# A change to a kernel

A Trainium2 kernel in raw Bass. Each change is traced through the code before it is run; then its result is given, and at the end why.

## The inputs

From the reference program:

~~~python
D_MODEL = 2048
BATCH = 1
SEQ = 256
DEPTH = 1
BRANCH_WIDTH = 1024
N_BRANCH = 3
GLA_HEADS = 4
GLA_DK = 128
GLA_DV = 256
GLA_RANK = 16
GLA_TAU = 16.0
GLA_CHUNK = 64
SWA_Q_HEADS = 16
SWA_KV_HEADS = 2
SWA_HEAD_DIM = 64
SWA_WINDOW = 128
MOBA_HEADS = 8
MOBA_HEAD_DIM = 128
MOBA_BLOCK = 256
MOBA_TOPK = 3
MOBA_Q_CHUNK = 16
DEEPNORM_ALPHA = (2 * DEPTH) ** 0.25
DEEPNORM_BETA = (8 * DEPTH) ** -0.25
LN_EPS = 1e-5
RMS_EPS = 1e-6
IN_SPLITS = (
    GLA_HEADS * GLA_DK, GLA_HEADS * GLA_DK, GLA_HEADS * GLA_DV, GLA_RANK, BRANCH_WIDTH,
    SWA_Q_HEADS * SWA_HEAD_DIM, SWA_KV_HEADS * SWA_HEAD_DIM, SWA_KV_HEADS * SWA_HEAD_DIM, BRANCH_WIDTH,
    MOBA_HEADS * MOBA_HEAD_DIM, MOBA_HEADS * MOBA_HEAD_DIM, MOBA_HEADS * MOBA_HEAD_DIM, BRANCH_WIDTH,
    N_BRANCH * D_MODEL,
)
VALUE_SEGMENTS = (2, 7, 11)
D_IN = sum(IN_SPLITS)
_first_inputs = first_inputs
_narrow_inputs = first_inputs
MIX_WIDTH = D_MODEL
CONV_CH = MIX_WIDTH // 2
CONV_GROUPS = 8
CHUNK = 64
def setup_inputs(seed=0):
    out = dict(first_inputs(seed))
    for name, value in second_inputs(seed + 1).items():
        if name != "x":
            out[name + "_2"] = value
    for name, value in third_inputs(seed + 2).items():
        if name != "x":
            out[name + "_3"] = value
    return out
def setup_inputs(seed=0):
    import zlib
    import numpy as np
    out = dict(_drawn_inputs(seed))
    spreads = {}
    factors = {'swa_sinks': 3.647, 'b_i_3': 6.288}
    for name, (base, spread) in spreads.items():
        noise = np.random.default_rng([zlib.crc32(name.encode()), seed]).standard_normal(out[name].shape)
        drawn = base * np.exp(spread * noise) if base else spread * noise
        out[name] = __import__('jax').numpy.asarray(drawn.astype(out[name].dtype))
    for name, factor in factors.items():
        out[name] = (out[name] * factor).astype(out[name].dtype)
    return out
~~~

## The kernel

This version passes the check below. Parts that the changes do not touch are left out, as marked.

~~~python
import math
from contextlib import ExitStack, contextmanager
import concourse.bass as bass
from concourse import mybir
import numpy as np
F32 = mybir.dt.float32
F32R = mybir.dt.float32r
I32 = mybir.dt.int32
ALU = mybir.AluOpType
ACT = mybir.ActivationFunctionType
AX = mybir.AxisListType.X
ds = bass.ds
P = 128
S = 256
D = 2048
KT = D // P
# ... lines 17 to 24 left out
G_H, G_RANK, G_TAU = 4, 16, 16.0
# ... lines 26 to 54 left out
R_DWW, R_DWB, R_CLG, R_CLB = 0, 31, 32, 33
R_SCW = 34
R_GLAB = R_SCW + SHORT_W * 3
R_MNG, R_CNG, R_GLAG = R_GLAB + 1, R_GLAB + 2, R_GLAB + 3
R_CM = R_GLAG + 1
T_GDNW = 2
R_ALL = 64
# ... lines 62 to 69 left out
MIXED = (0, 1, 2, 6, 7, 3, 4, 5)
MIXED2 = (4, 5, 0, 1, 2, 3, 6, 7)
# ... lines 72 to 77 stand in the diff
    LEFT = (116, 120, 122, 124, 126, 128, 130, 132, 134, 136, 138, 141)
    VALUES = (121, 123, 137, 139)
# ... lines 80 to 90 left out
class Count:
    def __init__(self):
        self.n, self.i, self.per = {}, None, {}
    def now(self, sem, k=0):
# ... lines 95 to 97 left out
    def next(self, sem, k=1):
        self.now(sem, k)
        return self.now(sem)
# ... lines 101 to 162 left out
def build(nc, I, out):
    plan, widths, landed = plan_weights()
    ctx = ExitStack()
    with ctx:
        free = [-(-nc.sbuf_base // 32) * 32]
        def sb(name, shape, dt=F32, at=None):
            if at is None:
                at = free[0]
                free[0] += -(-4 * int(np.prod(shape[1:])) // 32) * 32
            return nc.alloc_sbuf_tensor_at(name, shape, dt, offset=at)
        def sem(name):
            return ctx.enter_context(nc.semaphore(name))
# ... lines 175 to 178 left out
        x_both = sb("x_both", [P, KT, 2, S], F32R)
        x_hi, x_lo = x_both[:, :, 0], x_both[:, :, 1]
        xT = sb("xT", [P, 2 * KT, S], at=xT_at)
        xtok_at = free[0]
        xtok = sb("xtok", [P, 2, D])
        xtok_r = sb("xtok_r", [P, 2, D], F32R, xtok_at)
        ln_at = free[0]
        ln_gb = sb("ln_gb", [P, 2, D])
        ln_r = sb("ln_r", [P, 2 * D], F32R, ln_at)
        ARENA = 20480
        arena_at = free[0]
        arena = sb("arena", [P, ARENA])
        arena_r = sb("arena_r", [P, ARENA], F32R, arena_at)
        def rounded(name, at, *shape):
            return sb(name, [P, *shape], F32R, arena_at + 4 * at)
        y1_hi, y1_lo = rounded("y1_hi", 10240, 24, S), rounded("y1_lo", 0, 24, S)
        m_hi, m_lo = rounded("m_hi", 16384, KT, S), rounded("m_lo", 6144, KT, S)
        y_hi, y_lo = rounded("y_hi", 4096, KT, S), rounded("y_lo", 0, KT, S)
# ... lines 197 to 204 stand in the diff
        ndist = sb("ndist", [P, 384])
        levels = sb("levels", [P, 7, P])
        colp = sb("colp", [P, 8, R_ALL])
        small_at = free[0]
        small = sb("small", [P, 512])
        small_r = sb("small_r", [P, 512], F32R, small_at)
# ... lines 211 to 215 left out
        ps = ctx.enter_context(nc.psum_tensor("ps", [P, 8, 512], F32))
        def area(at, *shape, of=arena):
            n = int(np.prod(shape))
            assert at + n <= ARENA, (at, shape)
            v = of[:, at:at + n]
            if len(shape) == 2:
                v = v.rearrange("p (a b) -> p a b", b=shape[1])
            elif len(shape) == 3:
                v = v.rearrange("p (a b c) -> p a b c", b=shape[1], c=shape[2])
            return v
        def cols(at, n):
            return small[:, at:at + n]
        eps_ln, eps_rms, one, eps_diff = cols(0, 1), cols(1, 1), cols(2, 1), cols(3, 1)
# ... lines 229 to 259 left out
        gla_mm, gla_used, gla_vec, gla_act, gla_fac, gla_y = (sem(k) for k in (
# ... lines 261 to 277 left out
        sq_ready, ss_ready, root_ready = sem("sq_ready"), sem("ss_ready"), sem("root_ready")
        lam_landed, hid_ready = sem("lam_landed"), sem("hid_ready")
        ba_landed, ba_hi_ready, ba_ready, ba_mm, ba_out = (sem(k) for k in (
# ... lines 281 to 288 stand in the diff
            "tt_ready", "t_turned", "t_ready", "vT_ready", "vb_ready"))
        vn_mm, vn_ready, vb_cut, o_low, o_high, os_act = (sem(k) for k in (
            "vn_mm", "vn_ready", "vb_cut", "o_low", "o_high", "os_act"))
        y2_done, y2_hi = sem("y2_done"), sem("y2_hi")
# ... lines 293 to 299 stand in the diff
        y1 = area(0, 24, S)
# ... lines 301 to 307 left out
        a_sq, a_rn = area(13312, 8, S), area(15360, 4, S)
        a_at = ln_gb[:, 0, 0:4 * 384].rearrange("p (h n) -> p h n", h=4)
        s_q, s_kd, s_v = area(17408, 8, S), area(19456, 2, S), area(20224, 2, P)
        s_kT, s_vT = area(2560, S), area(2816, S, of=arena_r)
# ... lines 312 to 314 left out
        gated_r = area(17408, 2, 2, TW, of=arena_r)
        AT1 = 1536
        y2 = area(0, KT, S)
# ... lines 318 to 327 left out
        c_rows_r = [conv_rows(arena_r, 0), conv_rows(ln_r, 1)]
        ba_w = area(4096, KT, 16)
# ... lines 330 to 335 stand in the diff
        c_v_r = area(8192 + 16 * S, 8, S, of=arena_r)
        d_tt, d_tt_r, d_t = area(8192, 16, P), area(8192, 16, P, of=arena_r), area(10240, 16, P)
        d_vn, d_vb = area(12288, 2, 1024), area(2048, 2, 1024)
        d_l, d_at = area(14336, 8, 384), area(17408, 8, 384)
        d_osq, c_sq = area(8192, 8, S), area(14336, 8, S)
# ... lines 341 to 347 left out
        t_ln = tiny[:, 184:216].rearrange("p (f w t c) -> p f w t c", f=2, w=2, t=2)
# ... lines 349 to 351 left out
        t_gq, t_gw = tiny[:, 216:232].rearrange("p (t c) -> p t c", t=2), tiny[:, 232:233]
# ... lines 353 to 432 left out
        half = lambda v, u: v[64 * u:64 * u + 64]
# ... lines 434 to 446 left out
        def _(sp):
# ... lines 448 to 458 left out
            def rows(c):
                return slice(c * CH * P, (c + 1) * CH * P)
# ... lines 461 to 468 left out
            def parameters(c):
# ... lines 470 to 473 left out
                for dst, src in params[5 * (c - RING):5 * (c - RING) + 5]:
                    sp.dma_start(dst, src).then_inc(par_landed, 16)
# ... lines 476 to 544 left out
        def _(pool):
# ... lines 546 to 552 left out
        def _(pe):
# ... lines 554 to 634 left out
            def project(name, kind, src=stationary(x_hi, x_lo), width=TW, side=None, unroll=False, halves=False, norm=0,
                        late=lambda t: None):
                sec = plan[name]
                for t, u, it in tiles_of(pe, sec, unroll or norm > 0 or side is not None):
                    pe.wait_ge(tile_free[u], sec.tiles[u] + it)
                    tile(kind, u, sec.chunk(u, 0), sec.more(it), sec.chunks, src, width, side=side, halves=halves,
                         normed_next=norm if t == sec.n - 1 else 0, late=late(t))
            def keep_clock(u, times):
                for i in range(times):
                    pe.matmul(ps[:, 2 * u, 0:S], ident, upper[:, 0:S], start=True, stop=True)
# ... lines 645 to 648 left out
            def turn_hidden(it):
                u = 1 - plan["gu"].u0
                pe.wait_ge(staged, turn_count("gu", 0) + it)
                for e in range(4):
                    for h in range(2):
                        o = ps[:, 2 * u + e // 2, (e % 2) * S + h * P:(e % 2) * S + (h + 1) * P]
                        last = pe.transpose(o.bitcast(F32R), p_rows_r[:, h, e * P:(e + 1) * P], ident_r[:])
# ... lines 656 to 661 stand in the diff
                sec, base = plan[name], n.now(xTp_used)
# ... lines 663 to 676 left out
            def in_parts(parts):
                n.now(y_part, 4)
                def src(c, s):
# ... lines 680 to 683 left out
            def turned_tile(name, t):
                rows = list(by_token(name, t))[1]
# ... lines 686 to 737 left out
            def attention_steps(seq):
# ... lines 739 to 744 left out
                for s in range(4 * len(seq) + (8 if late else 6)):
# ... lines 746 to 760 left out
                    if s % 4 == 1 and 0 <= g < len(seq):
# ... lines 762 to 766 left out
                        for u in range(A.outs):
                            pe.wait_ge(probs_ready, at[probs_ready] + outs(g) + u + 1)
                            for c in range(3):
                                last = pe.transpose(ps[:, 6 + u, c * P:(c + 1) * P].bitcast(F32R),
                                                    A.p_r[:, u, c * P:(c + 1) * P], ident_r[:])
# ... lines 772 to 788 left out
                        last.then_inc(o_ready, 1)
# ... lines 790 to 796 stand in the diff
                if A.kind == "mlstm":
# ... lines 798 to 812 left out
            def third_mixers():
# ... lines 814 to 834 left out
                pe.matmul(ps[:, 7, 6:12], upper[:, 0:P], t_lf[:, 1], start=False, stop=True).then_inc(forget_mm, 1)
# ... lines 836 to 896 left out
            def first_mixers():
# ... lines 898 to 901 left out
                last.then_inc(gla_mm, 1)
                for _ in range(10):
                    yield
                for lv in range(8):
                    pe.wait_ge(gla_fac, lv + 1)
                    b = 4 + 2 * (lv % 2)
                    if lv >= 2:
                        pe.wait_ge(gla_used, lv - 1)
# ... lines 910 to 918 left out
                    last.then_inc(gla_mm, 1)
                    for _ in range(3 if lv < 7 else 2):
                        yield
                pe.wait_ge(gla_fac, 9)
                pe.wait_ge(gla_used, 7)
# ... lines 924 to 928 left out
                last.then_inc(gla_mm, 1)
                yield
                yield
                pe.wait_ge(gla_used, 9)
                for g in range(2):
# ... lines 934 to 939 left out
                    last.then_inc(gla_mm, 1)
# ... lines 941 to 944 left out
                for t in range(2):
                    last = pe.transpose(ps[:, 2 * plan["bkv"].u0, t * P:(t + 1) * P].bitcast(F32R),
                                        s_vT[:, t * P:(t + 1) * P], ident_r[:])
                last.then_inc(kv_turned, 1)
# ... lines 949 to 961 stand in the diff
                    yield
            def second_mixers():
# ... lines 964 to 971 stand in the diff
                        if at == Slots.head(h) + 2:
# ... lines 973 to 989 left out
            def narrow_step(at):
# ... lines 991 to 1003 left out
                if at == Slots.CUM + 1:
                    pe.wait_ge(g_ready, 1)
# ... lines 1006 to 1021 stand in the diff
                    pe.wait_ge(dt_ready, h)
# ... lines 1023 to 1028 left out
            def head_products(h):
                pe.wait_ge(silu2_done, 3 + h // 4)
# ... lines 1031 to 1051 left out
            def turn_values(i):
                f, t = i // 2, i % 2
                b = Slots.banks((1, 2, 9, 10)[i])[2][0]
                pe.wait_ge(silu2_done, 5 + f)
# ... lines 1056 to 1061 left out
            def level_left(j):
                f, lv = Slots.LEVELS[j]
                to = Slots.banks(j)[0][0]
                if j == 0:
                    pe.wait_ge(ln2_ready, 2)
# ... lines 1067 to 1112 left out
            def by_head(b, left, right):
# ... lines 1114 to 1116 left out
                last.then_inc(vn_mm, 1)
            def output_step(at):
# ... lines 1119 to 1129 left out
                if at == 3:
# ... lines 1131 to 1136 left out
                        last = pe.matmul(o[:, P:S], d_vn[:, 1, h * P:(h + 1) * P], d_at[:, h, S:384], start=False, stop=True)
                    last.then_inc(vn_mm, 1)
# ... lines 1139 to 1151 stand in the diff
                if at == 2:
                    pe.wait_ge(vb_cut, 1)
# ... lines 1154 to 1240 left out
        def _(act):
            n = Count()
            def link(ins):
                ins.then_inc(act_order, 1)
                act.wait_ge(act_order, n.next(act_order))
# ... lines 1246 to 1281 left out
            def stage(name, t, u):
# ... lines 1283 to 1285 left out
                act.activation(list(by_token(name, t))[0], ps[:, 2 * u:2 * u + 2, :], ACT.Copy).then_inc(staged, 1)
# ... lines 1287 to 1300 left out
            def prime_hidden(name):
                for c in range(AHEAD):
                    s = (plan[name].first + c) % RING
                    act.activation(h_hi[:, s], hid[:, c * CH:(c + 1) * CH, :], ACT.Copy).then_inc(h_primed_hi, 1)
            def take_x(groups):
                for g in groups:
                    act.wait_ge(xTp_ready, n.next(xTp_ready))
# ... lines 1308 to 1321 left out
            def exp_steps(seq):
# ... lines 1323 to 1327 left out
                for s in range(4 * len(seq) + (8 if late else 6)):
                    g, u = (s - 2) // 4, (s - 2) % 4
                    if u < 2 and 0 <= g < len(seq):
# ... lines 1331 to 1335 left out
                        for t, (c0, c1) in enumerate(((0, P), (P, 384))):
# ... lines 1337 to 1341 left out
                            sums = {} if A.kind == "mlstm" else {"accum_out": rsum[e][:, k:k + 1]}
                            last = act.activation(A.p[:, u, c0:c1], A.sm[:, u, c0:c1], ACT.Exp,
                                                  bias=nmax[e][:, k:k + 1], **sums)
                        last.then_inc(exp_done, 1)
                    g = (s - 8) // 4
                    if s % 4 == 0 and 0 <= g < len(seq):
# ... lines 1348 to 1350 left out
                        for u in range(A.outs):
                            act.wait_ge(probsT_ready, at[probsT_ready] + outs(g) + u + 1)
                            act.activation(A.pT[:, u], ps[:, 6 + u, 0:384], ACT.Copy).then_inc(probsT_out, 1)
                    yield
            def third_mixers():
# ... lines 1356 to 1361 left out
                act.activation(t_ef, t_ef, ACT.Ln, bias=one).then_inc(log_ready, 1)
                act.wait_ge(lam_sum, 1)
                act.activation(lam[:, 2:4], lam[:, 0:2], ACT.Exp).then_inc(lam_exp, 1)
# ... lines 1365 to 1385 left out
                for at, _ in enumerate(exp_steps(dif.seq())):
                    if at == 20:
                        act.wait_ge(cut_ready, 1)
                        act.activation(c3_sq[:, 0:3], c3_cut[:, 0:3], ACT.Square, scale=SHRINK).then_inc(sq3_ready, 1)
# ... lines 1390 to 1392 left out
                act.activation(c3_sq[:, 3:4], c3_cut[:, 3:4], ACT.Square, scale=SHRINK).then_inc(sq3_ready, 1)
# ... lines 1394 to 1419 left out
            def hi_part3(ready, a, b):
                if ready is not None:
                    act.wait_ge(y3_ready, ready)
                act.activation(y_hi[:, a:b], y3[:, a:b], ACT.Copy).then_inc(y3_hi, 1)
            def first_mixers():
                for _ in range(3):
                    yield
                act.wait_ge(gla_vec, 1)
                link(act.activation(a_e[:, 0], a_e[:, 0], ACT.Exp))
                act.activation(a_e[:, 0], a_e[:, 0], ACT.Ln, bias=one).then_inc(gla_act, 1)
                for _ in range(6):
                    yield
                for lv in range(8):
                    act.wait_ge(gla_vec, lv + 2)
                    act.activation(a_e[:, lv % 2], a_e[:, lv % 2], ACT.Exp).then_inc(gla_act, 1)
                    for _ in range(3):
                        yield
                for _ in range(5):
                    yield
                act.wait_ge(gla_y, 1)
                act.activation(a_sq[:, 0:4], y1[:, 0:4, :], ACT.Square)
# ... lines 1441 to 1447 stand in the diff
                for p in range(5):
                    hi_part(p)
                    for _ in range((1, 5, 8, 8, 0)[p]):
# ... lines 1451 to 1453 left out
            def hi_part(p):
                if p == 0:
# ... lines 1456 to 1467 stand in the diff
            for g in range(AHEAD):
# ... lines 1469 to 1471 left out
            def at_start(t):
                taken = opening(None)
                def before(c):
                    if t == 0:
                        taken(c)
                    elif c == 6:
                        act.wait_ge(par_landed, 16 * len(params))
                        act.activation(alr_hi, alr_w, ACT.Copy).then_inc(alr_hi_ready, 1)
# ... lines 1480 to 1532 left out
            def cross_half(u):
                act.activation(f_sg[:, u], ps[:, 4 * u:4 * u + 4, S:2 * S], ACT.Copy).then_inc(cross_out, 1)
            def hidden_out(it):
                u = 1 - plan["gu"].u0
                act.wait_ge(turned, turn_count("gu", 0) + it)
                act.activation(hid[:, ds(4 * it, 4) if not isinstance(it, int) else slice(4 * it, 4 * it + 4), :],
                               ps[:, 2 * u:2 * u + 2, :].rearrange("p a (b s) -> p (a b) s", b=2), ACT.Copy).then_inc(tile_free[u], 1)
# ... lines 1540 to 1553 left out
            def ba_rounded():
                act.wait_ge(ba_landed, 16)
                act.activation(ba_hi, ba_w, ACT.Copy).then_inc(ba_hi_ready, 1)
            def conv_inputs(f, side=None):
                sec = plan[f"cvg{f}"]
                for t, u, it in tiles_of(act, sec, True):
# ... lines 1560 to 1563 left out
                    if t == 0:
                        act.activation(c_h[f][:, :, HP:HP + S], v, ACT.Copy).then_inc(tile_free[u], 1)
                    else:
                        act.activation(c_acc[:, 4 * f:4 * f + 4], v, ACT.Sigmoid).then_inc(conv_rows_ready, 1)
            def turned_conv(f):
                u = plan[f"cvg{f}"].taken(1)[0]
                def before(c):
                    if c == 3:
                        act.wait_ge(turned, turn_count(f"cvg{f}", 1))
                        act.activation(c_h[f][:, :, HP:HP + S], ps[:, 2 * u:2 * u + 2, :].rearrange("p a (c s) -> p (a c) s", c=2),
                                       ACT.Copy).then_inc(tile_free[u], 1)
                return before
            def second_mixers():
                for at in range(1000):
                    if at == Slots.GATES + 2:
                        act.wait_ge(gate_pre, 1)
                        act.activation(t_A, gdnA, ACT.Exp)
                        link(act.activation(t_e, t_e, ACT.Exp))
                        act.activation(t_e, t_e, ACT.Ln, bias=one).then_inc(gate_act, 1)
                    if at == Slots.CUM + 2:
                        act.wait_ge(g_ready, 1)
                        act.activation(t_beta, t_lb, ACT.Exp).then_inc(gate_act, 1)
# ... lines 1586 to 1595 stand in the diff
                            unit(f)
                    if at == Slots.TURN[0]:
# ... lines 1598 to 1605 left out
                    for h in range(GD_H):
                        if at == Slots.head(h) + 2:
                            act.wait_ge(dt_ready, h + 1)
                            act.activation(d_dt[:, h % 2], d_dt[:, h % 2], ACT.Exp).then_inc(dt_exp, 1)
# ... lines 1610 to 1612 left out
            def short_silu(t):
                act.wait_ge(conv2_done, t + 1)
                v = c_qkv[:, 4 * t:4 * t + 4]
                act.activation(v, v, ACT.Silu).then_inc(silu2_done, 1)
                if t < 4:
                    act.wait_ge(silu2_done, t + 1)
                    if t >= 2:
                        act.wait_ge(sums2_ready, t - 1)
                    act.activation(d_sq2[:, t % 2], v, ACT.Square).then_inc(sq2_ready, 1)
            def level_middle(j):
# ... lines 1623 to 1625 left out
                act.activation(d_xs[r].rearrange("p a b -> p (a b)"), ps[r, bank, :], ACT.Copy).then_inc(xs_ready, 1)
            def unit(f):
                act.wait_ge(kk_ready, 4 * f + 4)
                act.activation(d_tt[:, 8 * f:8 * f + 8], ident.unsqueeze(1).to_broadcast([P, 8, P]), ACT.Copy).then_inc(unit_ready, 1)
            def copy_turned(f, lv, banks):
                for e, b in enumerate(banks):
                    act.wait_ge(t_turned, Slots.turns(f, lv) - 1 + e)
                    act.activation(d_t[:, 8 * f + 4 * e:8 * f + 4 * e + 4].rearrange("p a b -> p (a b)"), ps[:, b, :],
                                   ACT.Copy).then_inc(t_ready, 1)
            def output_step(at):
                flat = lambda b: ps[:, b:b + 2, :].rearrange("p a s -> p (a s)")
                if at in (1, 3):
                    act.wait_ge(vn_mm, at)
                    act.activation(d_vn[:, at // 2], flat(4), ACT.Copy).then_inc(vn_ready, 1)
                if at == 4:
                    act.wait_ge(vn_mm, 4)
                    act.activation(y2[:, 12:16].rearrange("p a s -> p (a s)"), flat(6), ACT.Copy).then_inc(o_high, 1)
                if at == 5:
                    act.wait_ge(o_high, 1)
# ... lines 1645 to 1659 stand in the diff
            def high_part(a, b, count):
                act.wait_ge(y2_done, count)
                act.activation(y_hi[:, a:b], y2[:, a:b], ACT.Copy).then_inc(y2_hi, 1)
            def conv_norm_step(at):
                if at == 3:
                    act.wait_ge(norm_vec, 2)
                    act.activation(c_sq, c_acc, ACT.Square).then_inc(norm_act, 1)
                if at == 6:
                    act.wait_ge(norm_mm, 2)
                    act.activation(c_sq[:, 0], ps[:, 7, 0:S], ACT.Ln, bias=eps_ln, scale=1.0 / 1024).then_inc(norm_act, 1)
# ... lines 1670 to 1677 stand in the diff
                                              scale=colp[:, t, R_CLG:R_CLG + 1])
                    link(last)
                    act.activation(y_hi[:, 4 * f:4 * f + 4], y2[:, 4 * f:4 * f + 4], ACT.Copy).then_inc(y2_hi, 1)
# ... lines 1681 to 1684 left out
            for t, u, it in tiles_of(act, sec, True):
                splits(sec, u, it, before=None if t else turned_conv(1), side=side, halves=True)
                act.wait_ge(tile_done[u], sec.taken(t)[1])
                if t >= 2:
                    act.wait_ge(conv2_done, t - 1)
                act.activation(c_raw[:, u, :, RP:RP + S], ps[:, 2 * u:2 * u + 2, :].rearrange("p a (c s) -> p (a c) s", c=2),
                               ACT.Copy).then_inc(tile_free[u], 1)
            sec = plan["z"]
            for t, u, it in tiles_of(act, sec, True):
                splits(sec, u, it, side=side, halves=True)
                act.wait_ge(tile_done[u], sec.taken(t)[1])
                act.wait_ge(conv2_done, 6)
# ... lines 1697 to 1717 left out
            def third_rows():
                act.wait_ge(kif_landed, 32)
                act.activation(kif_hi[:], kif_w, ACT.Copy).then_inc(kif_hi_ready, 1)
# ... lines 1721 to 1740 left out
            for t, u, it in tiles_of(act, sec, opens=True, closes=True):
# ... lines 1742 to 1749 left out
                act.activation(v, v, ACT.Relu).then_inc(relu_done, 1)
                act.wait_ge(relu_done, t + 1)
# ... lines 1752 to 1762 left out
        def _(dve):
            n = Count()
            def link(ins):
                ins.then_inc(dve_order, 1)
                dve.wait_ge(dve_order, n.next(dve_order))
# ... lines 1768 to 1771 left out
            def stt(o, a, s, b, op0, op1, **kw):
                return dve.scalar_tensor_tensor(o, a, s, b, op0, op1, **kw)
            pi, pj, px, py = (v.bitcast(I32) for v in (posi, posj, posx, posy))
            dve.wait_ge(pool_made, 2)
            tt(ident_r[:], pi, pj, ALU.is_equal).then_inc(ident_ready, 1)
            def constants():
                dve.memset(eps_ln, LN_EPS)
                dve.memset(eps_rms, RMS_EPS)
# ... lines 1780 to 1783 left out
                for h in range(D_H):
# ... lines 1785 to 1791 stand in the diff
                yield
                for i, (dst, cmp) in enumerate([
# ... lines 1794 to 1796 left out
                    link(tt(dst, pi, pj, cmp))
                    dve.tensor_scalar(dst, dst, NEG, None, ALU.mult)
# ... lines 1799 to 1810 left out
            def take_table():
                dve.wait_ge(tableT_ready, 1)
                dve.tensor_copy(colp[:].rearrange("p t r -> p (t r)"), ps[:, 4, :]).then_inc(table_ready, 1)
# ... lines 1814 to 1858 left out
            def take_x(groups):
                for g in groups:
                    dve.wait_ge(xh_ready, n.next(xh_ready))
                    lo, hi = (v[:, 2 * g:2 * g + 2, :] for v in (x_lo, x_hi))
                    tt(lo, ps[:, 4 + g % 4, :].rearrange("p (a s) -> p a s", a=2), hi.bitcast(F32), ALU.subtract).then_inc(xTp_used, 1)
            def split_y(y, a, b):
                link(dve.tensor_copy(y_hi[:, a:b], y[:, a:b]))
                tt(y_lo[:, a:b], y[:, a:b], y_hi[:, a:b].bitcast(F32), ALU.subtract).then_inc(y_part, 1)
                dve.wait_ge(y_part, n.next(y_part))
# ... lines 1868 to 1900 left out
            def attention_steps(seq, scale, mask, y):
# ... lines 1902 to 1915 left out
                def lowered(g, u):
# ... lines 1917 to 1923 left out
                    else:
# ... lines 1925 to 1936 left out
                        stt(sm, ps[:, 4 + u, 0:384], scale(A), added, ALU.mult, ALU.add).then_inc(logits_used, 1)
# ... lines 1938 to 1947 left out
                def weights(g, u):
# ... lines 1949 to 1951 left out
                    if A.kind == "diff":
# ... lines 1953 to 1958 left out
                        stt(p0[:, P:384], p1[:, P:384], r[:, 3:4], p0[:, P:384], ALU.mult, ALU.add).then_inc(probs_ready, 1)
# ... lines 1960 to 2045 left out
            def third_mixers():
# ... lines 2047 to 2126 left out
                dve.reciprocal(t_root[:, 0:12], t_root[:, 0:12]).then_inc(scale_ready, 1)
# ... lines 2128 to 2191 left out
            def first_mixers():
                yield
                dve.wait_ge(gla_mm, 1)
# ... lines 2195 to 2197 left out
                dve.wait_ge(dve_order, n.next(dve_order, G_H))
                yield
                stt(a_e[:, 0], a_b, -1.0, a_b, ALU.mult, ALU.min).then_inc(gla_vec, 1)
# ... lines 2201 to 2215 left out
                def sides(v, lv):
                    half = 1 << lv
                    v = v.rearrange("p h (c w) -> p (h c) w", w=2 * half)
                    return v[:, :, 0:half], v[:, :, half:2 * half]
                def level_factors(lv):
                    half = 1 << lv
# ... lines 2222 to 2226 left out
                def weigh_level(lv):
# ... lines 2228 to 2231 left out
                    dve.sem_inc(gla_fac, 1)
                def merge_level(lv):
                    dve.wait_ge(gla_mm, lv + 2)
                    b = 4 + 2 * (lv % 2)
                    if lv == 7:
                        dve.tensor_copy(a_at[:, :, P:S], ps[:, b, :].rearrange("p (h s) -> p h s", h=4)).then_inc(gla_used, 1)
# ... lines 2238 to 2245 left out
                    last.then_inc(gla_used, 1)
# ... lines 2247 to 2260 left out
                dve.sem_inc(gla_fac, 1)
# ... lines 2262 to 2265 left out
                for g in range(2):
                    dve.wait_ge(gla_mm, 11 + g)
# ... lines 2268 to 2276 left out
                dve.tensor_copy(s_v[:].rearrange("p a s -> p (a s)"), ps[:, 2 * u, 0:S]).then_inc(tile_free[u], 1)
# ... lines 2278 to 2293 stand in the diff
                                           lambda A: y1[:, 8:16] if A.kind == "swa" else y1[:, 16:24])
                yield
                for p in range(5):
                    lo_part(p)
                    for _ in range((1, 5, 8, 8, 0)[p]):
# ... lines 2299 to 2403 left out
            def whole(u, count):
                dve.wait_ge(cross_out, count)
# ... lines 2406 to 2478 left out
            def narrow_step(at):
# ... lines 2480 to 2487 left out
                if at == Slots.GATES:
# ... lines 2489 to 2491 left out
                    stt(t_e, t_ba, -1.0, t_ba, ALU.mult, ALU.min).then_inc(gate_pre, 1)
                if at == Slots.CUM:
# ... lines 2494 to 2496 left out
                    stt(t_g, t_x, -1.0, t_A.unsqueeze(1).to_broadcast([P, 2, 8]), ALU.mult, ALU.mult).then_inc(g_ready, 1)
# ... lines 2498 to 2502 left out
            def short_step(t, k):
# ... lines 2504 to 2511 left out
                else:
                    last.then_inc(conv2_done, 1)
            def head_gates(f):
                dve.wait_ge(ln2_ready, f + 1)
# ... lines 2516 to 2521 left out
                stt(t_gl[:, :, r], t_ln[:, f, 1], -0.5, t_lb[:, :, r], ALU.mult, ALU.add).then_inc(keys_ready, 1)
                dve.wait_ge(keys_ready, f + 1)
# ... lines 2524 to 2560 left out
                tt(d_vb[:, t, TW * f:TW * f + TW].rearrange("p (h c) -> p h c", h=4), ps[:, b, :].rearrange("p (h c) -> p h c", h=4),
                   t_beta[:, t, 4 * f:4 * f + 4].unsqueeze(2).to_broadcast([P, 4, P]), ALU.mult).then_inc(vb_ready, 1)
# ... lines 2563 to 2569 stand in the diff
                    tt(d_vb[:, 1], d_vb[:, 1], flat(6), ALU.add).then_inc(vb_cut, 1)
                if at == 4:
                    dve.wait_ge(vn_mm, 4)
                    dve.tensor_copy(rows(8, 12), flat(4)).then_inc(o_low, 1)
# ... lines 2574 to 2586 stand in the diff
                if at == 23:
                    low_part(12, 16, 4)
                    dve.wait_ge(y_part, 4)
                    over()
            def gated_z(t):
                u, count = plan["z"].taken(t)
                dve.wait_ge(turned, turn_count("z", t))
                v = y2[:, 8 + 4 * t:12 + 4 * t].rearrange("p (a b) s -> p a (b s)", a=2)
                link(tt(v, v, ps[:, 2 * u:2 * u + 2, :], ALU.mult))
                dve.sem_inc(tile_free[u], 1)
            def low_part(a, b, count):
                dve.wait_ge(y2_hi, count)
                tt(y_lo[:, a:b], y2[:, a:b], y_hi[:, a:b].bitcast(F32), ALU.subtract).then_inc(y_part, 1)
# ... lines 2600 to 2603 left out
            def conv_norm_step(at):
                if at == 3:
                    dve.wait_ge(norm_mm, 1)
# ... lines 2607 to 2619 stand in the diff
                for t, u, it in tiles_of(dve, sec, True):
                    splits(sec, u, it, before=opening(t, "cvg0") if f == 0 else None, side=side, halves=True)
                    if f == 0 and t == 0:
                        for k in range(SHORT_W):
                            last = dve.tensor_copy(scw[:, k, :].rearrange("p (a t) -> p a t", a=3),
                                                   colp[:, :, R_SCW + 3 * k:R_SCW + 3 * k + 3].rearrange("p t a -> p a t"))
# ... lines 2626 to 2710 left out
~~~

## The check

Each version is built for the chip and then run in the instruction-level simulator with its race detector on. The run must end, and the outputs must be finite and agree with the reference within bounds. A version can fail by a data race, a semaphore race, a deadlock, NaN or inf, wrong values, a read of memory that it has not written, or a refusal by the build. The simulator fills memory that was never written with NaN and refuses most reads of bytes that still belong to an earlier tile.

## Change 1, to the kernel above

~~~diff
--- before.py
+++ after.py
@@ -72,6 +72,7 @@
 class Slots:
     BA, BA_OUT, GATES, CUM = 2, 10, 12, 16
     SHORT, BUILD, OUT, CONV = 48, (92, 108), 144, 144
+    SUMS = (58, 74, 89, 105)
     FIRST = (102, 118)
     TURN = (105, 119)
     LEVELS = ((0, 1), (0, 2), (1, 1), (0, 3), (1, 2), (0, 4), (1, 3), (0, 5), (1, 4), (0, 6), (1, 5), (1, 6))
@@ -197,8 +198,9 @@
         h_hi, h_lo = rounded("h_hi", 16384, RING, CH, S), rounded("h_lo", 18432, RING, CH, S)
         ident_r = sb("ident_r", [P, P], F32R)
         ident = ident_r[:].bitcast(F32)
-        ones = sb("ones", [P, P])
+        share = sb("share", [P, P])
         upper = sb("upper", [P, S])
+        ones = upper[:, P:S]
         causal = sb("causal", [P, 384])
         band = sb("band", [P, 384])
         causalT = sb("causalT", [P, 384])
@@ -281,8 +283,8 @@
             "ba_landed", "ba_hi_ready", "ba_ready", "ba_mm", "ba_out", ))
         gate_pre, gate_act, g_ready = (sem(k) for k in (
             "gate_pre", "gate_act", "g_ready", ))
-        conv2_done, silu2_done, sq2_ready, sums2_ready, ln2_ready, keys_ready = (sem(k) for k in (
-            "conv2_done", "silu2_done", "sq2_ready", "sums2_ready", "ln2_ready", "keys_ready"))
+        conv2_done, silu2_done, sq2_ready, sums2_ready, sums2_rows, rows2_turned, ln2_ready, keys_ready = (sem(k) for k in (
+            "conv2_done", "silu2_done", "sq2_ready", "sums2_ready", "sums2_rows", "rows2_turned", "ln2_ready", "keys_ready"))
         x2_ready, dt_ready, dt_exp, kk_ready, built = (sem(k) for k in (
             "x2_ready", "dt_ready", "dt_exp", "kk_ready", "built"))
         tt_ready, t_turned, t_ready, vT_ready, vb_ready = (sem(k) for k in (
@@ -293,7 +295,7 @@
         norm_vec, norm_mm, norm_act, crs_done = (
             sem(k) for k in ("norm_vec", "norm_mm", "norm_act", "crs_done"))
         staged, turned, conv_rows_ready = sem("staged"), sem("turned"), sem("conv_rows_ready")
-        cross_out, gate_silu, up_whole, relu_done = (sem(k) for k in ("cross_out", "gate_silu", "up_whole", "relu_done"))
+        cross_out, relu_done = (sem(k) for k in ("cross_out", "relu_done"))
         wide_order = sem("wide_order")
         unit_ready, xp_ready, xs_ready, yp_ready, inv_ready = (sem(k) for k in (
             "unit_ready", "xp_ready", "xs_ready", "yp_ready", "inv_ready"))
@@ -330,6 +332,7 @@
         ba_both, nar_ba = rounded("ba_both", 4352, KT, 32), area(4864, S)
         ba_hi, ba_lo = ba_both[:, :, 0:16], ba_both[:, :, 16:32]
         d_sq2 = area(4096, 2, 4, S)
+        d_sums, d_sums_r = area(16384, 4, S), area(16384, 4, S, of=arena_r)
         d_xs = area(5120, 8, P // 2)
         d_dt = area(6144, 2, 2, 384)
         c_qkv = area(8192, 24, S)
@@ -656,6 +659,10 @@
                 last.then_inc(turned, 1)
             def turn_out(t):
                 turn("om", t, lambda h, e: e_gate_r[:, t, h, e * P:(e + 1) * P], 3)
+            def sum_rows(o, j, src, start=True, stop=True):
+                return pe.matmul(o[32 * j:32 * j + 32], ones[:, 0:32], src, start=start, stop=stop)
+            def spread_rows(o, j, src):
+                return pe.matmul(o, share[32 * j:32 * j + 32], src[32 * j:32 * j + 32], start=True, stop=True)
             def spread(o, column):
                 return pe.transpose(o.bitcast(F32R), column.to_broadcast([P, P]), ident_r[:])
             def project_opening(name, normed=True, side=None, kind="F", late=lambda t: None, behind_pair=None):
@@ -790,7 +797,7 @@
                     yield
             def inputs_of(A):
                 if A.kind == "swa":
-                    pe.wait_ge(root_ready, n.next(root_ready, 2))
+                    pe.wait_ge(gla_used, 10)
                     pe.wait_ge(tile_free[plan["bkv"].u0], plan["bkv"].taken(0)[1])
                 if A.kind == "moba":
                     taken("cqk")
@@ -949,13 +956,17 @@
                 yield
                 yield
                 pe.wait_ge(sq_ready, n.next(sq_ready))
-                for g in range(2):
-                    for e in range(2):
-                        v = a_sq[:, 4 * g:4 * g + 4, :].rearrange("p (h e) s -> p h e s", e=2)
-                        last = pe.matmul(ps[:, 4 + g, :].rearrange("p (h s) -> p h s", h=2), ones[:], v[:, :, e, :],
-                                         start=(e == 0), stop=(e == 1))
-                    last.then_inc(ss_ready, 1)
-                for _ in range(8):
+                for e in range(2):
+                    for h in range(G_H):
+                        last = sum_rows(ps[:, 4, 0:S], h, a_sq[:, 2 * h + e], start=(e == 0), stop=(e == 1))
+                last.then_inc(ss_ready, 1)
+                for _ in range(3):
+                    yield
+                pe.wait_ge(gla_fac, 10)
+                for h in range(G_H):
+                    last = spread_rows(ps[:, 4 + h, 0:S], h, a_rn[:, 0])
+                last.then_inc(gla_mm, 1)
+                for _ in range(5):
                     yield
                 yield from attention_steps(first_pairs)
                 while True:
@@ -964,8 +975,11 @@
                 for at in range(1000):
                     narrow_step(at)
                     for t in range(4):
-                        if at in (Slots.SHORT + 16 * t + 9, Slots.SHORT + 16 * t + 10):
-                            head_sums(t, at - Slots.SHORT - 16 * t - 9)
+                        if at == Slots.SUMS[t]:
+                            head_sums(t)
+                    for f in range(2):
+                        if at == Slots.SUMS[2 + f] + 1:
+                            turn_sums(f)
                     for h in range(GD_H):
                         if at == Slots.head(h):
                             spread_gates(h)
@@ -1006,16 +1020,23 @@
                     pe.matmul(ps[:, 6, 0:8], upper[:, 0:P], t_g[:, 0], start=True, stop=True)
                     pe.matmul(ps[:, 6, 8:16], ones[:], t_g[:, 0], start=True, stop=False)
                     pe.matmul(ps[:, 6, 8:16], upper[:, 0:P], t_g[:, 1], start=False, stop=True).then_inc(ba_mm, 1)
-            def head_sums(t, c):
-                if c == 0:
-                    pe.wait_ge(sq2_ready, t + 1)
-                    if t == 3:
-                        pe.wait_ge(ln2_ready, 1)
+            def head_sums(t):
+                pe.wait_ge(sq2_ready, t + 1)
+                if t >= 2:
+                    pe.wait_ge(sums2_rows, t - 1)
+                if t == 3:
+                    pe.wait_ge(ln2_ready, 1)
                 for h in range(4):
-                    i = (t % 2) * 16 + (t // 2) * 8 + c * 4 + h
-                    last = pe.matmul(ps[:, 7, i:i + 1], d_sq2[:, t % 2, h, c * P:(c + 1) * P], ones[:, 0:1], start=True, stop=True)
-                if c == 1:
-                    last.then_inc(sums2_ready, 1)
+                    last = pe.matmul(ps[32 * h:32 * h + 32, 7, (t % 2) * S:(t % 2) * S + S], ones[:, 0:32], d_sq2[:, t % 2, h],
+                                     start=True, stop=True)
+                last.then_inc(sums2_ready, 1)
+            def turn_sums(f):
+                pe.wait_ge(sums2_rows, 3 + f)
+                for w in range(2):
+                    for c in range(2):
+                        at = (2 * w + c) * P
+                        last = pe.transpose(ps[:, 7, at:at + P].bitcast(F32R), d_sums_r[:, 2 * w + f, c * P:(c + 1) * P], ident_r[:])
+                last.then_inc(rows2_turned, 1)
             def spread_gates(h):
                 pe.wait_ge(keys_ready, h // 4 + 1)
                 if h:
@@ -1139,13 +1160,16 @@
                 if at == 6:
                     pe.wait_ge(os_act, 1)
                     for half in range(2):
-                        for j in range(2):
-                            i = 2 * half + j
-                            if i == 3:
-                                pe.wait_ge(norm_act, 2)
-                            last = pe.matmul(ps[:, 4 + i, :], ones[:], d_osq[:, 2 * i:2 * i + 2].rearrange("p a s -> p (a s)"),
-                                             start=True, stop=True)
-                        last.then_inc(vn_mm, 1)
+                        for j in range(4):
+                            last = sum_rows(ps[:, 4, half * S:(half + 1) * S], j, d_osq[:, 4 * half + j])
+                    last.then_inc(vn_mm, 1)
+                if at == 10:
+                    pe.wait_ge(os_act, 3)
+                    pe.wait_ge(norm_act, 2)
+                    for half in range(2):
+                        for j in range(4):
+                            last = spread_rows(ps[:, 4 + j, half * S:(half + 1) * S], j, d_osq[:, half])
+                    last.then_inc(vn_mm, 1)
             def conv_norm_step(at):
                 def channel_sums(src):
                     pe.matmul(ps[:, 7, 0:S], ones[:], src, start=True, stop=True).then_inc(norm_mm, 1)
@@ -1441,7 +1465,8 @@
                 yield
                 act.activation(a_sq[:, 4:8], y1[:, 4:8, :], ACT.Square).then_inc(sq_ready, 1)
                 yield
-                roots(a_rn, G_H, 1.0 / S, eps_rms)
+                act.wait_ge(ss_ready, 1)
+                act.activation(a_rn[:, 0], ps[:, 4, 0:S], ACT.Sqrt, bias=eps_rms, scale=1.0 / S).then_inc(root_ready, 1)
                 for _ in range(7):
                     yield
                 yield from exp_steps(first_pairs)
@@ -1456,12 +1481,6 @@
                     act.wait_ge(o_used, len(first_pairs))
                 act.wait_ge(y_gated, p + 1)
                 act.activation(y1_hi[:, 4 * p:4 * p + 4, :], y1[:, 4 * p:4 * p + 4, :], ACT.Copy).then_inc(y_hi_ready, 1)
-            def roots(dst, heads, scale, eps):
-                for g in range(heads // 2):
-                    act.wait_ge(ss_ready, n.next(ss_ready))
-                    last = act.activation(dst[:, 2 * g:2 * g + 2, :].rearrange("p a s -> p (a s)"), ps[:, 4 + g % 4, :],
-                                          ACT.Sqrt, bias=eps, scale=scale)
-                    last.then_inc(root_ready, 1)
             def ln_root(e):
                 act.wait_ge(var_ready, n.next(var_ready))
                 act.activation(stat[:, 28 + e:29 + e], stat[:, 3 + 2 * e:4 + 2 * e], ACT.Sqrt, bias=eps_ln).then_inc(std_ready, 1)
@@ -1586,10 +1605,15 @@
                     for t in range(6):
                         if at == Slots.SHORT + 16 * t + 7:
                             short_silu(t)
+                    for t in range(4):
+                        if at == Slots.SUMS[t] + 1:
+                            act.wait_ge(sums2_ready, t + 1)
+                            act.activation(d_sums[:, t], ps[:, 7, (t % 2) * S:(t % 2) * S + S], ACT.Copy).then_inc(sums2_rows, 1)
                     for f in range(2):
                         if at == (91, 107)[f]:
-                            act.wait_ge(sums2_ready, 3 + f)
-                            act.activation(t_ln[:, f].rearrange("p w t c -> p (w t c)"), ps[:, 7, 16 * f:16 * f + 16], ACT.Ln,
+                            act.wait_ge(rows2_turned, 1 + f)
+                            sums = ps[:, 7].rearrange("p (b h r) -> p b h r", b=4, r=32)[:, :, :, 0]
+                            act.activation(t_ln[:, f].rearrange("p w t c -> p (w t) c"), sums, ACT.Ln,
                                            bias=eps_rms).then_inc(ln2_ready, 1)
                     for f in range(2):
                         if at == Slots.FIRST[f] - 1:
@@ -1645,15 +1669,12 @@
                     act.wait_ge(o_low, 1)
                     act.activation(d_osq, y2[:, 8:16], ACT.Square).then_inc(os_act, 1)
                 if at == 7:
-                    for half in range(2):
-                        act.wait_ge(vn_mm, 5 + half)
-                        r = d_osq[:, 4 * half:4 * half + 4].rearrange("p a s -> p (a s)")
-                        act.activation(r, flat(4 + 2 * half), ACT.Ln, bias=eps_rms, scale=1.0 / (P * P)).then_inc(os_act, 1)
-                    for half in range(2):
-                        act.wait_ge(os_act, 2 + half)
-                        r = d_osq[:, 4 * half:4 * half + 4]
-                        act.activation(r, r, ACT.Exp, scale=-0.5).then_inc(os_act, 1)
-                if at == 9:
+                    act.wait_ge(vn_mm, 5)
+                    r = d_osq[:, 0:2].rearrange("p a s -> p (a s)")
+                    act.activation(r, ps[:, 4, :], ACT.Ln, bias=eps_rms, scale=1.0 / (P * P)).then_inc(os_act, 1)
+                    act.wait_ge(os_act, 2)
+                    act.activation(r, r, ACT.Exp, scale=-0.5).then_inc(os_act, 1)
+                if at == 12:
                     high_part(8, 12, 1)
                 if at == 22:
                     high_part(12, 16, 2)
@@ -1670,8 +1691,8 @@
                 if at == 7:
                     act.wait_ge(norm_act, 2)
                     act.activation(c_sq[:, 0], c_sq[:, 0], ACT.Exp, scale=-0.5).then_inc(norm_act, 1)
-                if at in (10, 12):
-                    f = at // 2 - 5
+                if at in (15, 18):
+                    f = at // 3 - 5
                     act.wait_ge(crs_done, f + 1)
                     for t in range(4 * f, 4 * f + 4):
                         last = act.activation(y2[:, t], c_acc[:, t], ACT.Silu, bias=colp[:, t, R_CLB:R_CLB + 1],
@@ -1785,7 +1806,7 @@
                     dve.memset(slopes_c[:, h:h + 1], 2.0 ** (-8.0 * (h + 1) / D_H))
                 yield
                 dve.memset(ones[:], 1.0)
-                dve.memset(upper[:, P:S], 1.0)
+                dve.memset(share[:], 1.0 / 32)
                 for m in (causal, causalT):
                     dve.memset(m[:, P:S], 0.0)
                 link(tt(upper[:, 0:P], pi, pj, ALU.is_ge))
@@ -2278,16 +2299,16 @@
                 yield
                 yield
                 yield
-                dve.wait_ge(root_ready, n.next(root_ready, 2))
-                for h in range(G_H):
-                    last = dve.reciprocal(a_rn[:, h], a_rn[:, h])
-                    if h < G_H - 1:
-                        yield
-                link(last)
-                yield
+                dve.wait_ge(root_ready, 1)
+                dve.reciprocal(a_rn[:, 0], a_rn[:, 0]).then_inc(gla_fac, 1)
+                for _ in range(4):
+                    yield
+                dve.wait_ge(gla_mm, 13)
                 for e in range(2):
                     ya = y1[:, 0:8].rearrange("p (h e) s -> p h e s", e=2)[:, :, e, :]
-                    stt(ya, ya, colp[:, e, R_GLAG:R_GLAG + 1], a_rn, ALU.mult, ALU.mult)
+                    last = stt(ya, ya, colp[:, e, R_GLAG:R_GLAG + 1], ps[:, 4:8, 0:S], ALU.mult, ALU.mult)
+                    if e == 1:
+                        last.then_inc(gla_used, 1)
                     yield
                 yield from attention_steps(first_pairs, lambda A: 64.0 ** -0.5 if A.kind == "swa" else float(P) ** -0.5,
                                            lambda A: band[:] if A.kind == "swa" else causal[:],
@@ -2563,7 +2584,6 @@
             def output_step(at):
                 flat = lambda b: ps[:, b:b + 2, :].rearrange("p a s -> p (a s)")
                 rows = lambda a, b: y2[:, a:b].rearrange("p a s -> p (a s)")
-                root = lambda a: d_osq[:, a:a + 4].rearrange("p a s -> p (a s)")
                 if at == 2:
                     dve.wait_ge(vn_mm, 2)
                     dve.wait_ge(vb_ready, 4)
@@ -2574,13 +2594,12 @@
                 if at == 6:
                     dve.wait_ge(os_act, 1)
                     gated_z(0)
-                if at == 8:
-                    dve.wait_ge(os_act, 4)
-                    stt(rows(8, 12), rows(8, 12), t_gw, root(0), ALU.mult, ALU.mult).then_inc(y2_done, 1)
-                if at == 9:
+                if at == 11:
+                    dve.wait_ge(vn_mm, 6)
+                    stt(y2[:, 8:12], y2[:, 8:12], t_gw, ps[:, 4:8, 0:S], ALU.mult, ALU.mult).then_inc(y2_done, 1)
+                if at == 13:
                     low_part(8, 12, 1)
-                    dve.wait_ge(os_act, 5)
-                    link(stt(rows(12, 16), rows(12, 16), t_gw, root(4), ALU.mult, ALU.mult))
+                    link(stt(y2[:, 12:16], y2[:, 12:16], t_gw, ps[:, 4:8, S:2 * S], ALU.mult, ALU.mult))
                 if at == 20:
                     gated_z(1)
                     dve.sem_inc(y2_done, 1)
@@ -2607,13 +2626,13 @@
                     stt(c_acc, ps[:, 7:8, 0:S].to_broadcast([P, 8, S]), -1.0 / 1024, c_acc, ALU.mult, ALU.add).then_inc(norm_vec, 1)
                     dve.wait_ge(norm_act, 1)
                     channel_sum(c_sq, c_sq)
-                if at == 9:
+                if at == 14:
                     dve.wait_ge(norm_act, 3)
                     for f in range(2):
                         v = c_acc[:, 4 * f:4 * f + 4]
                         tt(v, v, c_sq[:, 0:1].to_broadcast([P, 4, S]), ALU.mult).then_inc(crs_done, 1)
-                if at in (11, 13):
-                    f = at // 2 - 5
+                if at in (17, 21):
+                    f = at // 4 - 4
                     low_part(4 * f, 4 * f + 4, f + 2)
             def conv_inputs(f, side=None):
                 sec = plan[f"cvg{f}"]
~~~

### Trace

1. The hunks, in order.
- `Slots.SUMS = (58, 74, 89, 105)` added.
- `ones` becomes `upper[:, P:S]`; new tile `share` [128,128].
- New semaphores `sums2_rows`, `rows2_turned`; `gate_silu`, `up_whole` dropped.
- `d_sums`/`d_sums_r` at arena 16384, shape [4,S].
- PE helpers `sum_rows` (output partitions 32j..) and `spread_rows` (input partitions 32j..).
- `inputs_of` swa: `gla_used >= 10` replaces the `root_ready` wait.
- PE `first_mixers`: sums into bank 4, spreads into banks 4..7.
- PE `second_mixers`, `head_sums`, `turn_sums`: bank 7.
- PE `output_step`: sums into bank 4, spreads into 4..7.
- ACT: one Sqrt, `roots` removed, `d_sums` copies, strided Ln, Ln/Exp on `d_osq[:, 0:2]`, slots moved.
- DVE: `share` memset, one reciprocal, `stt` reading PSUM, slots moved.

2. Constants. `ones` is still set by `dve.memset(ones[:], 1.0)`, which also covers the removed memset of `upper[:, P:S]`. `share` gets 1/32, so summing 32 equal rows returns the value. SBUF size is unchanged. Uses of the two dropped semaphores do not appear in the printed lines.

3. GLA sums: does one quadrant's `start` spoil another's? Issue order is e=0: h=0..3 with `start=True`, then e=1: h=0..3 accumulating. Each writes bank 4, partitions 32h..32h+31. The Trainium skill, "PSUM — Partial Sum Buffer", states that a first matmul clears bits over its bank only in the quadrants it writes, that different column tiles may share a bank, and that different row tiles writing one bank at once collide and need software synchronisation. The four groups are column tiles in separate quadrants, so the sums stand. The index `2*h+e` matches the old `(h e)` split.

4. GLA counts. `gla_mm`: 1, plus 8 levels = 9, then 10, then g=0,1 gives 11, 12 (DVE waits `11 + g`). The spread makes 13, as DVE waits. `gla_fac`: 8 from `weigh_level`, 9 at line 2261, 10 from the reciprocal. `gla_used`: the passing code waits 9, and the e=1 `stt` adds the tenth, provided hidden lines add none. The chain is ss_ready 1 → Sqrt → root_ready 1 → reciprocal → gla_fac 10 → spread. The spread therefore overwrites bank 4 only after ACT has read it. The four spreads are four row tiles into banks 4, 5, 6, 7, one bank each. `gla_used >= 10` holds the swa scores off those banks; only the second `stt` carries the increment, on an in-order queue. Banks 6 and 7 are newly written here; their latest earlier readers (`merge_level`, the g loop) are DVE instructions ahead of the reciprocal.

5. `head_sums`, bank 7, slot by slot.
- 58: t=0 writes columns 0:256; ACT copies at 59 after `sums2_ready >= 1`.
- 74: t=1 waits `sq2_ready >= 2` only and writes columns 256:512. ACT's copy at 59 read this bank. `sq2_ready` 2 comes from the Square at slot 48+16+7 = 71, later on ACT's queue than the copy, so the two do not overlap.
- 89: t=2 waits `sums2_rows >= 1` (write after read of columns 0:256), and `sq2_ready` 3 at slot 87 follows the copy at 75.
- 90: ACT copies t=2 (`sums2_rows` 3); PE `turn_sums(0)` waits 3 and writes all 512 columns.
- 91: ACT Ln after `rows2_turned >= 1`, giving `ln2_ready` 1.
- 105: t=3 waits `ln2_ready >= 1`. 106: copy, `turn_sums(1)` waits 4. 107: Ln.
Each of these waits is met by work of an earlier slot, or earlier in the chain of the same slot, so no cycle forms among them. `short_silu` still waits `sums2_ready >= t-1` before reusing `d_sq2`.

6. Indices of the turn. For f=0, w=0,1 read `d_sums_r[:, 0]` and `[:, 2]`, that is t=0 and t=2; the old layout `(t%2)*16 + (t//2)*8 + c*4 + h` has f = t%2, w = t//2. Block (2w+c), column 32h holds head h for token p. The view `p (b h r)` at r=0 gives [4,4] in order (w, c, h), equal to `t_ln[:, f]` as `(w t) c`. Values agree, apart from any rounding in the float32r transpose, which the Trainium skill does not describe.

7. Who writes `d_sums_r`? `turn_sums` reads `d_sums_r`, a view of `arena_r` (float32r). The only new write is `act.activation(d_sums[:, t], ps[:, 7, ...], ACT.Copy)`, a view of `arena` (fp32). These are two tensors placed at `arena_at`. No printed line writes those bytes under the `arena_r` name. The passing code has cases on both sides:
- `ident_r`, `y_hi`, `x_both` exist as float32r and are written so; `s_vT` exists as float32r, its writer left out; `ident` is the bitcast the other way.
- `d_tt` and `d_tt_r` form the same pair as here, and `unit(f)` writes `d_tt` under the fp32 name; `c_v_r` aliases `c_qkv`, written by Silu as fp32. The reads of `d_tt_r` and `c_v_r` are left out.
So aliased pairs exist in the passing version, but the printed lines do not show one read with only an fp32-name write. The suspicion stays open: refusal at build or a stale-byte read is possible, not shown.

8. Is arena 16384..17408 free? `d_l` spans 14336..17408 as [8,384]; 16384−14336 = 2048 = 5·384+128, so `d_sums` covers head 5 from column 128 and heads 6, 7. `d_sums` lives from slot 59 to 106, with `[:, 1]` (16640..16896) and `[:, 3]` (17152..17408) needed until 106. The slots for building `d_l` are given as `BUILD = (92, 108)`; if the second value serves heads 4..7, their writes begin no earlier than 108. `keys_ready` 2 follows `ln2_ready` 2, which follows `turn_sums(1)`, and `spread_gates(h)` waits `keys_ready >= h//4+1`, so work for heads 4..7 is ordered after the last read. The writers of `d_l` are left out. `m_hi` and `h_hi` also start at 16384; their last readers before slot 59 are left out too. `c_qkv` ends at 14336 and `c_sq` at 16384, both clear.

9. Bank 7 is now used in full. `narrow_step` printed uses bank 6; `conv_norm_step` uses bank 7 at the output slots. `Slots.banks` for `level_left` (from slot 116) is left out; `level_left(0)` waits `ln2_ready >= 2`, which closes the Ln read at 107.

10. `output_step`. `vn_mm` is 4 before; sums give 5, spreads 6. `os_act`: Square 1, Ln 2, Exp 3. At 6 the eight sums use disjoint column halves and quadrants, each start and stop; bank 4's earlier reader is behind `o_low` → Square → `os_act` 1. Ln overwrites `d_osq[:, 0:2]` after `vn_mm >= 5`. At 10 spreads wait `os_act >= 3`; the two writes to bank 4+j share row tile j. Bank 7's readers are closed by `norm_act >= 2`, bank 6's by `o_high`. DVE reads after `vn_mm >= 6`; head 4·half+j maps to `y2[:, 8+4·half+j]`. One PSUM input per `stt`. `gated_z(0)` then the `stt` at 11: `link` inside `gated_z` orders them. The `stt` at 13 reads `y2[:, 12:16]`, written before `o_high`, covered through `os_act` and `vn_mm` 6.

11. `y2_hi` order. ACT: 12 (count 1), 15 (f=0, 2), 18 (f=1, 3), 22 (4). DVE waits 1 at 13, 2 at 17 (17//4−4 = 0), 3 at 21 (f=1), 4 at 23; `crs_done` comes at 14, after DVE's 13, and ACT's 12 needs only `y2_done` 1 from 11. Consistent. What reuses banks 4..7 after DVE's read at 13 is left out.

12. Weighing. Counts, indices and bank orders close on printed lines. The riskiest new access is the float32r read of `d_sums_r`, ordered by `pe.wait_ge(sums2_rows, 3 + f)` but written under the other name; the existing `d_tt`/`d_tt_r` pair suggests such aliasing is accepted. Next comes the overlap with `d_l` and `h_hi`, then matmul tiles at partition 96. No fault is certain from the printed lines, so a pass is the forecast, with modest confidence.

Verdict before the run: it passes the check (chance of passing: 56 in 100).

### Result

The version passed the check.

## Why change 1 passed

A near version failed with a data race:

~~~text
PsumBankConflict: PSUM bank conflict (core 0): DVE READ(ps) and the earlier PE WRITE(ps) both use PSUM bank 4, partitions 0-31, and nothing orders them: the earlier instruction is PE instruction #6800 and engine DVE is only synchronized with PE instructions through #6799.
Prior Instruction I-10106 :  PE Matmult out=[dt.float32@ps_set+2304:[[4096, 128], [1, 256]]] in=[dt.float32@arena_58_set+8448:[[20480, 32], [1, 256]], dt.float32@share_69_set:[[128, 32], [1, 128]]] start_tensor_calc=True stop_tensor_calc=True tile_size=(32, 128) tile_position=(0, 0) 
[cut]
~~~

From that version to this one:

~~~diff
--- before.py
+++ after.py
@@ -1170,5 +1170,5 @@
                         for j in range(4):
                             last = spread_rows(ps[:, 4 + j, half * S:(half + 1) * S], j, d_osq[:, half])
-                        last.then_inc(vn_mm, 1)
+                    last.then_inc(vn_mm, 1)
             def conv_norm_step(at):
                 def channel_sums(src):
@@ -2600,5 +2600,4 @@
                 if at == 13:
                     low_part(8, 12, 1)
-                    dve.wait_ge(vn_mm, 7)
                     link(stt(y2[:, 12:16], y2[:, 12:16], t_gw, ps[:, 4:8, S:2 * S], ALU.mult, ALU.mult))
                 if at == 20:
~~~

The weak spot is `output_step`, where the eight `spread_rows` at 10 fill banks 4..7, one column half at a time, and DVE reads them. The deciding rule is in the Trainium skill, "PSUM — Partial Sum Buffer": two engines on one bank × quadrant collide even at disjoint columns, so the guard goes by bank. The message agrees.

The passing version puts `last.then_inc(vn_mm, 1)` after both halves. That page states that matmuls complete in program order, so `dve.wait_ge(vn_mm, 6)` covers all eight writes, for the `stt` at 11 and the one at 13.

The near version incremented once per half. Count 6 came after half 0 and released DVE while half 1 was still writing columns 256:512 of the same banks. The prior matmul I-10106 writes `ps_set+2304` = 4·512+256, which is bank 4, half 1. It reads arena 8448 = 8192+256, which is `d_osq[:, 1]`, on 32 partitions at tile position (0, 0). That makes it half 1, j=0. It is #6800, and DVE was synchronized only through #6799. The DVE read is cut from the message; it is likely the `stt` at 11 on `ps[:, 4:8, 0:S]`. The near version's `dve.wait_ge(vn_mm, 7)` guarded only the read at 13. A chip run: not run.

The trace in hindsight. The forecast was right. Step 10 decided it: "sums give 5, spreads 6" and "DVE reads after `vn_mm >= 6`" are correct. It did not say that a single increment after both halves is what keeps DVE off banks still being written, and step 12 left this out of its ranking.

The result settles, for the build and simulator only, the fp32-written `d_sums` read as `d_sums_r` (step 7), the arena overlap at 16384 (step 8) and the tiles at partition 96 (step 12).

These rested on left-out lines: step 4 (`gla_used` count, the g loop's banks), step 7 (the writer of `s_vT`), step 8 (`BUILD`, the `d_l` writers), step 9 (`Slots.banks`) and step 11 (later reuse of banks 4..7).

To carry over. When a change packs several matmul results into column halves of the same PSUM banks, check that the increment which releases a reader on another engine follows the last matmul into those banks, not only the last one into the columns it reads, or that the later matmuls are ordered after that reader.
